# A change to a kernel

A Trainium2 kernel in Tile. Each change is traced through the code before it is run; then its result is given, and at the end why.

## The inputs

From the reference program:

~~~python
D_MODEL = 1024
BATCH = 1
SEQ = 512
DEPTH = 1
HEAD_DIM = 64
NSA_HEADS = 8
NSA_KV_GROUPS = 2
NSA_HPG = NSA_HEADS // NSA_KV_GROUPS
RWKV_HEADS = 8
D_NSA = NSA_HEADS * HEAD_DIM
D_RWKV = RWKV_HEADS * HEAD_DIM
D_MIX = D_NSA + D_RWKV
D_KV = NSA_KV_GROUPS * HEAD_DIM
CMP_BLOCK = 32
CMP_STRIDE = 16
CMP_HIDDEN = 128
SEL_BLOCK = 64
SEL_TOPN = 16
WINDOW = 512
Q_BLOCK = 128
N_BUCKETS = 32
MAX_DISTANCE = 128
LORA_W = 64
LORA_A = 64
LORA_G = 128
D_FF = 2816
CONV_W = 3
NORM_EPS = 1e-6
GN_EPS = 64e-5
NEG_INF = -1e30
FORCE_SCORE = 1e9
NSA_SPLITS = (D_NSA, D_KV, D_KV, D_KV, D_KV, D_KV, D_KV, 3 * NSA_HEADS)
RWKV_SPLITS = (D_RWKV, D_RWKV, D_RWKV, LORA_W, LORA_A, LORA_G)
D_NSA_IN = sum(NSA_SPLITS)
D_RWKV_IN = sum(RWKV_SPLITS)
D_IN = D_NSA_IN + D_RWKV_IN
kernel_name = 'hymba_nsa_rwkv7_convffn'
_first_inputs = setup_inputs
_narrow_inputs = setup_inputs
~~~

The reference program's inputs, by name, type and shape:

~~~text
x: float32 [1, 512, 1024]
norm1_g: float32 [1, 1024]
w_in: float32 [1, 1024, 3096]
q_norm_g: float32 [1, 64]
k_norm_g: float32 [1, 3, 64]
cmp_pos: float32 [1, 2, 32, 64]
cmp_w1: float32 [1, 2, 2048, 128]
cmp_b1: float32 [1, 2, 128]
cmp_w2: float32 [1, 2, 128, 64]
cmp_b2: float32 [1, 2, 64]
rel_bias: float32 [32, 8]
rwkv_mu: float32 [1, 1792]
w0: float32 [1, 512]
w2: float32 [1, 64, 512]
a0: float32 [1, 512]
a2: float32 [1, 64, 512]
g2: float32 [1, 128, 512]
k_k: float32 [1, 512]
k_a: float32 [1, 512]
r_k: float32 [1, 8, 64]
ln_x_w: float32 [1, 512]
ln_x_b: float32 [1, 512]
w_out: float32 [1, 1024, 1024]
norm2_g: float32 [1, 1024]
ffn_up: float32 [1, 1024, 5632]
conv_w: float32 [1, 3, 5632]
conv_b: float32 [1, 5632]
ffn_down: float32 [1, 2816, 1024]
~~~

## The kernel

This version passes the check below. Parts that the changes do not touch are left out, as marked.

~~~python
import base64
import math
import zlib
from contextlib import ExitStack
import numpy as np
import concourse.bass as bass
import concourse.tile as tile
from concourse import mybir
from concourse._compat import with_exitstack
F32 = mybir.dt.float32
F32R = mybir.dt.float32r
AF = mybir.ActivationFunctionType
ALU = mybir.AluOpType
AX = mybir.AxisListType
T = 512
# ... lines 16 to 20 left out
for _n, _w in (("n1g", 8), ("n2g", 8), ("mu", 14), ("w0", 4), ("a0", 4), ("kk", 4), ("ka", 4), ("rk", 4),
               ("lnw", 4), ("lnb", 4), ("qg", 1), ("kg", 3), ("cb", 44), ("cw", 132)):
    FV[_n] = (_o, _w)
    _o += _w
# ... lines 25 to 31 stand in the diff
ORDER = [('nsa_take',),
         ('krv', 0),
         ('lora',),
# ... lines 35 to 39 left out
         ('nsa', 2, ('rw', 'py', 'ot', 'rp')),
# ... lines 41 to 49 left out
         ('nsa', 0, ('mm', 'ot', 'rp', 'rw')),
         ('nsa', 1, ('mm', 'rp', 'ot', 'rp')),
         ('norm',),
         ('v', 3),
         ('prep', 3),
# ... lines 55 to 64 stand in the diff
         ('key', 1, 0),
         ('query', 2),
         ('score', 1),
         ('attend', 0),
         ('key', 0, 1),
# ... lines 70 to 76 stand in the diff
         ('attend', 3),
         ('attend', 4),
         ('comp', 1),
# ... lines 80 to 102 left out
_TURNS = (
# ... lines 104 to 175 left out
    "a(n~fLy?x!;1mF2I_E&A=lyp76D;}~V^v-cT`F-ryJ6eyu)U8pbp!V;IqIQSAv@<+^w7y_g*0T#L|MHekd^EZGbx@tJio<n^HBV8%>O6UF<X$DK>"
    "gy1viZ5~gF8ZqOf|c`os(UIRIOD&IbzMCJ?vmd)s`FV13gagA$b%=iRq}nd&wj<z>|hRVXKZdW=e^uBz+do2tV+M4NhAr}`pp^EuH&)v#WD0kZ=X"
    "XxQCOyTeY#;UnQ87BfP44nDl^8Zf~hu>l`cQKeDG|ig8zQi%P8_M6z5-F=XfvlpZe|5rnXyC@ZPqgj|I<PH<SDvsj5_N8}O=)rpk^ZE!M$31K+^2"
    "l;lhu_qA>CK38*#>w=rL0K4yQYFGCLPJEu6*8R3q9PMMDXE|JC4Rg=7w2fam25UZi&uV$eR*Pf0p0{b*1O?62`=!+6?s-l_#Bs!TvU6l1>4A8rvA"
    "?@`zGGXp3byJ58!KbQRhz56e;O%qj3$@uGa2O*D3J>`fLioCuPP4~_|Nv;8z^qwa2;k#L+dL6@7pTY!j*8&)UAoRSXzdsSwWogb8)}a|KxSwu{wX"
    "|B4?5R>}$L^Z`?>6IjPEKvCGY5PHpm^#7w6n-sso1-TEE25tmt8;GXaF@hf}4Nn7K0k@!z?T5YK<s}RpFYh!=O9>(Qv+|p90ASH2KQ)xdfE3aD-d"
    "y%o9RC{Vc#8aG#=W8p#DwJRHAf6YVkX`b~Zk=v>WS4%72#KKD3f@wQBO?hiE1d+-yyGbT4-!c+zs~f>d>Jp>G>7Gk<#Ta-<>Mk_gxtY!$%5Og8lT"
    "9s3@5J7rT&+{eIki5(SN>Ho2tH+j@O7M<i;b*u0!Q-tEf@(@0`(I;)v@uadeTNG~hjXPY$S~y~J_PYcJ`vrlmv;b6%^Y?nhPIhiSSO-F31agL~iR"
    "GONz^C%70q<Ljyi_5&lu#lcoqg)Pj+xTmUXu|AgH%&nM|l<)9QHrp%eW+~-Ukr78(z0C}B>xM2;ujw`IrLJ#Yw!*rIPUP_agY&TNNqJIaW^OGp=g"
    "#&&#pjk%N7*P#?*F_-9T5<`Ul92FU=<||T-|kw=A6Y7RLO*X9S;-dIJ5g}U?X*;X7}H59;%1Tt%(Ouw=yH>#BLSbt!50+0i5CB>Fjvz6H7lGO<Yx"
    "<uG95r)|OKiP!)fBwdh)En!~;I=2o-+mm&XP5a;Lxe1vxXF;7}yJK>%1f~U?=IN}}gKEP6IssRb`G;=JT=c$<AL|bjC|3wRJp{=wz3Ea+ozfuV2Y"
    "M57_s_-SfV-NL_2J0pRJhx(XS8rNhZ-!5Q>u-Je?Yi5C?CyPic4;XshT!SPS)UWU>(q>lQ|h#MGTq>l7l-w*CQ`T0K@Dpr){LG8by}ghrPY9k-bV"
    "lZw7<MyrRtt{&s$3!kysO}dt1Y;g1fF6|K;M<Dcb)7F~bMV")
# ... lines 189 to 195 stand in the diff
    def new(self, ap, tag):
        self.tag[ap.tensor.name] = tag
        return ap
    def release(self, turns):
        turns = range(len(self.held)) if turns is None else turns
        assert sorted(turns) == list(range(len(self.held)))
        with self.tc.manual_schedule():
            for i in turns:
                self.held[i]()
        self.held = None
class _Eng:
    def __init__(self, eng, order, other=None):
        self._e, self._o, self._x = eng, order, other
# ... lines 209 to 218 left out
def hymba_kernel(ctx: ExitStack, tc: tile.TileContext, xT, wst, wf, wtA, wtB, wtC, fv, la, g2, relb, pos, cw1, cb1, cw2, cb2,
                 wout, fup, fdn, cc, bo, eye, oh, outT, tap=None, upto=99):
    nc = tc.nc
    order = _Order(tc)
    S, PE, SP = (_Eng(e, order) for e in (nc.scalar, nc.tensor, nc.sync))
    V, G = _Eng(nc.vector, order, nc.gpsimd), _Eng(nc.gpsimd, order, nc.vector)
    if tap is None:
        tap = lambda name, ap: None
    P = ctx.enter_context(tc.tile_pool(name="P", bufs=1))
    ps = ctx.enter_context(tc.tile_pool(name="ps", bufs=1, space=bass.MemoryType.PSUM))
    dram = ctx.enter_context(tc.tile_pool(name="dram", bufs=1, space=bass.MemoryType.DRAM))
    NH, NB2, NS = 35, 24, 8
    def T(shape, dt, tag, name, bufs):
        return order.new(P.tile(shape, dt, tag=tag, name=name, bufs=bufs), tag)
    def H(name, dt=F32):
        return T([128, 1024], dt, "H", name, NH)
    def t2(name, tag="t2"):
        return T([128, 528], F32, "w", name, NB2)
    def zz(name):
        return t2(name, "zz")
    def sm(name, n, tag="sm"):
        return T([128, 64], F32, "sm", name, NS)[:, :n]
    def PS(tag):
        return order.new(ps.tile([128, 512], F32, tag="ps", name=tag, bufs=8), "ps")
# ... lines 243 to 248 left out
        S.copy(out=hi[:, :n], in_=raw[:, :n])
# ... lines 250 to 259 left out
        PE.matmul(out, wh, xh, start=first, stop=False)
        PE.matmul(out, wh, xl, start=False, stop=False)
        PE.matmul(out, wl, xh, start=False, stop=last)
# ... lines 263 to 266 left out
    zcol = const([128, 1], F32, "zcol")
    S.activation(out=zcol, in_=wu[:, 0:1], func=AF.Identity)
    pwu = PS("wu")
    for _ in range(10):
        PE.matmul(pwu[:, 0:128], wu, wu, start=True, stop=True)
    def fvc(name, i=0, rows=slice(0, 128)):
        o, w = FV[name]
        return fvt[rows, o + i:o + i + 1]
# ... lines 275 to 278 left out
    SP.dma_start(cct, cc)
    def ccs(name):
        o, w = CC[name]
# ... lines 282 to 291 stand in the diff
    V.tensor_scalar(out=omm, in0=fvs("mu"), scalar1=-1.0, scalar2=1.0, op0=ALU.mult, op1=ALU.add)
    hka, omka, hw0, ha0 = (const([128, 4], F32, n) for n in ("hka", "omka", "hw0", "ha0"))
    for dst, n in ((hka, "ka"), (hw0, "w0"), (ha0, "a0")):
        V.tensor_scalar(out=dst, in0=fvs(n), scalar1=0.5, scalar2=None, op0=ALU.mult)
    V.tensor_scalar(out=omka, in0=hka, scalar1=-1.0, scalar2=1.0, op0=ALU.mult, op1=ALU.add)
    rstd = const([128, 4], F32, "rstd")
    rstdB = const([128, 512], F32, "rstdB")
    lat = T([128, 512], F32, "w", "lat", NB2)
    SP.dma_start(lat, la)
    LH = [T([128, 512], F32R, "w", n, NB2) for n in ("LHw", "LHa")]
    LL = T([128, 512], F32R, "w", "LL", NB2)
    TX = [T([128, 512], F32R, "w", n, NB2) for n in ("TXw", "TXa")]
    lrow = slice(0, 64), slice(64, 128)
# ... lines 305 to 307 left out
        V.tensor_tensor(out=LL[lrow[i]], in0=lat[lrow[i]], in1=LH[i][lrow[i]].bitcast(F32), op=ALU.subtract)
    g2t = T([128, 512], F32, "w", "g2t", NB2)
    SP.dma_start(g2t, g2)
    wcs = const([128, 4, 16], F32, "wcs")
    gates = const([128, 4, 8, 3], F32, "gates")
    SG = T([128, 512], F32, "w", "SG", NB2)
    def on(*op):
        return G if op in POOL else V
    def bc(ap, shape):
        return ap.broadcast_to(shape)
    def rstd_bcast(ss_sb, rs, rsB, tag):
        pst = PS(tag)
        for tt in range(4):
            PE.matmul(pst[:, tt:tt + 1], ss_sb[:, tt * 128:(tt + 1) * 128], ones, start=True, stop=True)
        V.tensor_scalar(out=rs, in0=pst[:, 0:4], scalar1=1.0 / 1024, scalar2=1e-6, op0=ALU.mult, op1=ALU.add)
        G.tensor_tensor(out=rs, in0=rs, in1=mhalf[:, 0:4], op=ALU.pow)
# ... lines 324 to 326 left out
        for tt in range(4):
# ... lines 328 to 331 left out
    X = []
    ssq = rstdB
    for kt in range(8):
# ... lines 335 to 341 left out
        S.activation(out=xh, in_=xr, func=AF.Identity, scale=fvc("n1g", kt))
        V.scalar_tensor_tensor(out=xl, in0=xr, scalar=fvc("n1g", kt), in1=xh.bitcast(F32), op0=ALU.mult,
                               op1=ALU.subtract)
        if kt == 0:
            S.activation(out=ssq, in_=xr, func=AF.Square)
        else:
            sq = t2("sq")[:, 0:512]
            S.activation(out=sq, in_=xr, func=AF.Square)
            G.tensor_tensor(out=ssq, in0=ssq, in1=sq, op=ALU.add)
        for half in range(2):
# ... lines 352 to 364 left out
    def shift_mix(f, out):
        p = proj_f(f)
        z = zz("z")
        V.tensor_tensor(out=z[:, 1:513], in0=p, in1=rstdB, op=ALU.mult)
        G.memset(z[:, 0:1], 0.0)
        zp = zz("zp")
        S.activation(out=zp[:, 0:512], in_=z[:, 0:512], func=AF.Copy, scale=fvc("mu", f))
# ... lines 372 to 374 left out
            b = b.rearrange("p (x y) -> p x y", y=out.shape[2])
        V.scalar_tensor_tensor(out=out, in0=a, scalar=omm[:, f:f + 1], in1=b, op0=ALU.mult, op1=ALU.add)
# ... lines 377 to 383 stand in the diff
        o.K, o.R = kr[:, 0:512], kr[:, 512:1024]
        shift_mix(2 + 3 * j, o.K)
        shift_mix(3 + 3 * j, o.R)
    def vproj(j):
        o = JJ[j]
        o.VV = H("VV")
        o.VVv = o.VV.rearrange("p (c s t) -> p c s t", c=16, s=2)
        G.memset(o.VVv[:, :, 0, :], 0.0)
# ... lines 392 to 407 stand in the diff
        lora2(pw, 0, j)
        sgw = t2("sgw")[:, 0:512]
        S.activation(out=sgw, in_=pw, func=AF.Tanh, scale=0.5, bias=hw0[:, j:j + 1])
        V.tensor_scalar(out=sgw, in0=sgw, scalar1=0.5, scalar2=0.5, op0=ALU.mult, op1=ALU.add)
        pa = PS("rp")
        lora2(pa, 1, j)
        a = t2("a")[:, 0:512]
        S.activation(out=a, in_=pa, func=AF.Tanh, scale=0.5, bias=ha0[:, j:j + 1])
        V.tensor_tensor_scan(out=sgw, data0=reset, data1=sgw, initial=0.0, op0=ALU.mult, op1=ALU.add)
        W = t2("W")
        Wv = W.rearrange(c16, c=16)
        G.memset(Wv[:, :, 0:1], 1.0)
        S.activation(out=Wv[:, :, 1:33], in_=sgw.rearrange(c16, c=16), func=AF.Exp, scale=-DEC)
        iW = t2("iW")[:, 0:512]
        S.activation(out=iW, in_=sgw, func=AF.Exp, scale=DEC)
        iW3 = iW.rearrange(c16, c=16)
        V.tensor_copy(wcs[:, j], Wv[:, :, 32])
        sq = t2("sqk")[:, 0:512]
        S.activation(out=sq, in_=K, func=AF.Square, scale=fvc("kk", j))
        pn = PS("rp")
        for tt in range(4):
            PE.matmul(pn[:, 2 * tt:2 * tt + 2], sq[:, tt * 128:(tt + 1) * 128], sel, start=True, stop=True)
        r8 = sm("r8", 8)
        V.tensor_scalar(out=r8, in0=pn[:, 0:8], scalar1=1e-24, scalar2=None, op0=ALU.max)
        G.tensor_tensor(out=r8, in0=r8, in1=mhalf[:, 0:8], op=ALU.pow)
        rb = t2("rbk")[:, 0:512]
        V.tensor_copy(rb.rearrange("p (h d) -> p h d", d=64),
                      bc(r8.rearrange("p (h o) -> p h o", o=1), [128, 8, 64]))
        pb = PS("rp")
        for tt in range(4):
            PE.transpose(out=pb[:, tt * 128:(tt + 1) * 128], in_=rb[:, tt * 128:(tt + 1) * 128], identity=ident)
        kkn = t2("kkn")[:, 0:512]
        V.scalar_tensor_tensor(out=kkn, in0=K, scalar=fvc("kk", j), in1=pb, op0=ALU.mult, op1=ALU.mult)
# ... lines 441 to 447 stand in the diff
                               op1=ALU.mult)
# ... lines 449 to 455 stand in the diff
        V.tensor_tensor(out=rl, in0=R, in1=rh.bitcast(F32), op=ALU.subtract)
        pbn = PS("rp")
        PE.matmul(pbn, bones, rh, start=True, stop=False)
        PE.matmul(pbn, bones, rl, start=False, stop=True)
        V.tensor_tensor(out=gr.bv[:, jj].rearrange(c16, c=16), in0=pbn.rearrange(c16, c=16), in1=VVv[:, :, 1, :],
                        op=ALU.mult)
        pt = PS("rp")
        for tt in range(4):
            PE.transpose(out=pt[:, tt * 128:(tt + 1) * 128], in_=Af[:, tt * 128:(tt + 1) * 128], identity=ident)
        S.copy(out=gr.At[:, jj], in_=pt.rearrange("p (a k) -> p a k", a=4))
        for half in range(2):
            pt = PS("rp")
# ... lines 468 to 474 stand in the diff
                            in0=BK[:, half * 512:half * 512 + 512].rearrange("p (c x) -> p c x", c=8),
                            in1=bc(Wv[:, 8 * half:8 * half + 8, 32:33], [128, 8, 64]), op=ALU.mult)
            pt = PS("rp")
# ... lines 478 to 497 stand in the diff
        Zd = dram.tile([2, 2, 16, 32, 32], F32, name=f"Zd{g}")
        Uh, Zh = H("U"), H("Z")
        for o in js:
            JJ[o].XT = H("XT").rearrange("p (h a x) -> p h a x", h=2, a=4)
        Ub = Uh.rearrange("p (s t) -> p s t", s=32)
        Zb, tmp = (Zh[:, i * 512:i * 512 + 512].rearrange("p (s t) -> p s t", s=16) for i in range(2))
# ... lines 504 to 510 stand in the diff
                p0 = 64 * par + 32 * c2
                SP.dma_start(Ub[p0:p0 + 32], Ld[c2].rearrange("s x t -> x s t"))
        for par in range(2):
# ... lines 514 to 529 stand in the diff
            V.tensor_tensor(out=tv, in0=bc(Zb[:, 0:r, jj:jj + 1], [128, r, n]),
                            in1=bc(Ub[:, jj:jj + 1, jj + 1:32], [128, r, n]), op=ALU.mult)
            V.tensor_tensor(out=Zb[:, 0:r, jj + 1:32], in0=Zb[:, 0:r, jj + 1:32], in1=tv, op=ALU.add)
        for par in range(2):
            SP.dma_start(Zd.rearrange("c j x (s e) t -> e (c j x) s t", e=2)[par], Zb[64 * par:64 * par + 64])
        for jj in range(2):
            o = JJ[js[jj]]
            xv = o.XT.rearrange("p h a x -> p (h a) x")
# ... lines 538 to 543 stand in the diff
            for tt in range(4):
# ... lines 545 to 652 stand in the diff
    post = const([128, 32], F32, "post")
    S.dma_start(post, pos)
    zt = zz("zt")[:, 0:512]
    G.memset(zt, 0.0)
# ... lines 657 to 661 left out
    def compress(kv):
        x2 = H("X2").rearrange("p (g t) -> p g t", g=2)
        p = proj_f(14 + kv)
        kz = zz("kz")[:, 0:512]
        V.tensor_tensor(out=kz, in0=p, in1=rstdB, op=ALU.mult)
# ... lines 667 to 679 left out
    def cmp_mlp():
# ... lines 681 to 690 left out
        c2 = t2("c2")
# ... lines 692 to 697 left out
        V.tensor_tensor(out=hx, in0=pc[:, 0:128], in1=cb1t, op=ALU.add)
        V.tensor_tensor(out=hu, in0=hx, in1=hx, op=ALU.mult)
        V.tensor_scalar(out=hu, in0=hu, scalar1=0.044715, scalar2=1.0, op0=ALU.mult, op1=ALU.add)
        V.tensor_tensor(out=hu, in0=hu, in1=hx, op=ALU.mult)
        S.activation(out=hu, in_=hu, func=AF.Tanh, scale=math.sqrt(2.0 / math.pi))
        V.scalar_tensor_tensor(out=hx, in0=hu, scalar=1.0, in1=hx, op0=ALU.add, op1=ALU.mult)
        V.tensor_scalar(out=hx, in0=hx, scalar1=0.5, scalar2=None, op0=ALU.mult)
        pt = PS("ot")
        PE.transpose(out=pt[:, 0:128], in_=hx, identity=ident)
        S.copy(out=hT, in_=pt[:, 0:128])
# ... lines 708 to 712 left out
        V.tensor_tensor(out=kcv, in0=pc2[0:64, 0:128], in1=cb2t, op=ALU.add)
        for kv in range(2):
            cmp_out(kv, kcv[:, kv * 64:kv * 64 + 64])
    def cmp_out(kv, kc):
        if kv == 0:
            sq, ss = sm("sqc", 64)[0:64], sm("ssc", 1)[0:64]
# ... lines 719 to 724 left out
            pt = PS("ot")
            PE.transpose(out=pt[:, 0:64], in_=kd.rearrange("p u d -> p (u d)"), identity=ident[0:64, 0:64])
            pv = pt[:, 0:64].rearrange("p (g c) -> p g c", g=2)
# ... lines 728 to 752 left out
    def nsa(ci, tags):
# ... lines 754 to 762 left out
        for tt in range(4):
# ... lines 764 to 766 left out
            sq = zz("sqn")
# ... lines 768 to 782 left out
            else:
                for br, a in ((0, 0), (1, 256)):
                    pv = p[:, a:a + 128].rearrange("p (g d) -> p g d", g=2)
# ... lines 786 to 791 left out
            V.tensor_reduce(out=ssq4[:, tt, o:o + nh], in_=sq[:, 0:nh * 64].rearrange("p (h d) -> p h d", d=64),
                            axis=AX.X, op=ALU.add)
    def nsa_norm():
        V.tensor_scalar(out=rq, in0=ssq4, scalar1=1.0 / 64, scalar2=1e-6, op0=ALU.mult, op1=ALU.add)
        for tt in range(4):
            G.tensor_tensor(out=rq[:, tt], in0=rq[:, tt], in1=mhalf[:, 0:12], op=ALU.pow)
        V.tensor_scalar(out=rq[:, :, 0:8], in0=rq[:, :, 0:8], scalar1=0.125, scalar2=None, op0=ALU.mult)
# ... lines 799 to 818 left out
    def keys(br, g):
        kd = zz("kdup")[:, 0:512].rearrange("p (a u d) -> p a u d", a=4, u=2)
        i = 8 + 2 * br + g
        G.tensor_tensor(out=kd, in0=bc(ksw[:, :, br, g * 64:g * 64 + 64].rearrange("p a (u d) -> p a u d", u=1),
                                       [128, 4, 2, 64]),
                        in1=bc(rq[:, :, i:i + 1].rearrange("p a (u d) -> p a u d", u=1), [128, 4, 2, 64]),
                        op=ALU.mult)
        pt = PS("rp")
        for tt in range(4):
            PE.transpose(out=pt[:, tt * 128:(tt + 1) * 128], in_=kd[:, tt].rearrange("p u d -> p (u d)"),
                         identity=ident)
        k2_ = H("K2", F32R).rearrange("p (z s) -> p z s", z=2)
        K2[br][g] = k2_
        S.activation(out=k2_[:, 0], in_=pt, func=AF.Identity, scale=fvc("kg", 1 + br))
        V.scalar_tensor_tensor(out=k2_[:, 1], in0=pt, scalar=fvc("kg", 1 + br), in1=k2_[:, 0].bitcast(F32),
                               op0=ALU.mult, op1=ALU.subtract)
    def queries(hp):
        q2_ = H("Q2", F32R).rearrange("p (h t) -> p h t", h=2)
        Q2[hp] = q2_
        for th in range(2):
# ... lines 839 to 844 left out
            pt = PS("rp")
# ... lines 846 to 855 left out
    def comp(g):
# ... lines 857 to 859 left out
        for h4 in range(4):
# ... lines 861 to 865 left out
        V.tensor_tensor(out=Lt, in0=pc, in1=BC[0][:, g], op=ALU.add)
        pt = PS("rp")
# ... lines 868 to 873 left out
        V.tensor_reduce(out=m16, in_=ptv, axis=AX.X, op=ALU.max)
        V.tensor_tensor(out=Lv, in0=ptv, in1=bc(m16.rearrange("p (h o) -> p h o", o=1), [128, 16, 32]), op=ALU.subtract)
        S.activation(out=L, in_=L, func=AF.Exp)
        V.tensor_reduce(out=z16, in_=Lv, axis=AX.X, op=ALU.add)
        V.reciprocal(out=z16, in_=z16)
        z44 = z16.rearrange("p (a h) -> p a h", a=4)
        V.tensor_tensor(out=z44, in0=z44, in1=gates[:, :, 4 * g:4 * g + 4, 0], op=ALU.mult)
        V.tensor_tensor(out=z16[:, 0:4], in0=z16[:, 0:4], in1=bc(ccs("row"), [128, 4]), op=ALU.mult)
        on("pc", g).tensor_tensor(out=Lv, in0=Lv, in1=bc(z16.rearrange("p (h o) -> p h o", o=1), [128, 16, 32]),
                                  op=ALU.mult)
        pt = PS("rp")
        for qb in range(4):
            PE.transpose(out=pt[:, qb * 128:(qb + 1) * 128], in_=L[:, qb * 128:(qb + 1) * 128], identity=ident)
        S.copy(out=Pc[0][:, g], in_=pt)
        V.tensor_tensor(out=Pc[1][:, g], in0=pt, in1=Pc[0][:, g].bitcast(F32), op=ALU.subtract)
    def back(ap, n):
        return bass.AP(tensor=ap.tensor, offset=ap[:, n - 1:n].offset, ap=[ap.ap[0], [-1, n]])
    MNh, MNl, bias = [None] * 2, [None] * 2, [None] * 8
# ... lines 892 to 901 left out
        for h4 in range(4):
# ... lines 903 to 914 left out
        V.tensor_scalar(out=st[:, 4:8], in0=st[:, 0:4], scalar1=-1.0, scalar2=None, op0=ALU.mult)
        for h4 in range(4):
            S.activation(out=Es[h4], in_=Es[h4], func=AF.Exp, bias=st[:, 4 + h4:5 + h4], accum_out=st[:, 8 + h4:9 + h4])
        V.reciprocal(out=st[:, 0:4], in_=st[:, 8:12])
        V.tensor_tensor(out=st[:, 0:4], in0=st[:, 0:4], in1=gates[:, qb, 4 * g:4 * g + 4, 1 + br], op=ALU.mult)
        hn = 1 if n == 384 else 512 // n
        for h4 in range(0, 4, hn):
# ... lines 922 to 926 left out
    def values(g, qb, br, Es, ot):
        for kb in range(qb + 1):
            pt = PS("rp")
# ... lines 930 to 942 left out
        for h2 in range(2):
# ... lines 944 to 946 left out
        S.copy(out=MNh[g][:, :, qsl], in_=of)
        V.tensor_tensor(out=MNl[g][:, :, qsl], in0=of, in1=MNh[g][:, :, qsl].bitcast(F32), op=ALU.subtract)
# ... lines 949 to 967 left out
        S.activation(out=TH[0:64], in_=TH[0:64], func=AF.Tanh)
# ... lines 969 to 975 left out
        PE.matmul(out, LL[lrow[i], c], TX[i][lrow[i]], start=False, stop=True)
    def gate():
        shift_mix(1, SG)
        S.activation(out=SG, in_=SG, func=AF.Tanh, scale=0.5)
        V.tensor_scalar(out=SG, in0=SG, scalar1=0.5, scalar2=0.5, op0=ALU.mult, op1=ALU.add)
# ... lines 981 to 995 left out
    for m in range(8):
# ... lines 997 to 1005 left out
        V.tensor_tensor(out=x1[:, c], in0=p, in1=xr, op=ALU.add)
        S.activation(out=hh[:, c], in_=x1[:, c], func=AF.Identity, scale=fvc("n2g", m))
        V.scalar_tensor_tensor(out=hl[:, c], in0=x1[:, c], scalar=fvc("n2g", m), in1=hh[:, c].bitcast(F32),
                               op0=ALU.mult, op1=ALU.subtract)
        if m == 0:
            S.activation(out=ssq, in_=x1[:, c], func=AF.Square)
        else:
            sq = t2("sq2")[:, 0:512]
            S.activation(out=sq, in_=x1[:, c], func=AF.Square)
            G.tensor_tensor(out=ssq, in0=ssq, in1=sq, op=ALU.add)
        X1.append(x1[:, c])
        H2.append((hh[:, c], hl[:, c]))
# ... lines 1018 to 1024 stand in the diff
        for half in range(2):
            f = half * 22 + j
            p = PS(("mm", "rp", "rw")[j % 3])
            for kt, hi, lo in wtiles(fup[f], 0, 8):
                mm3(p, hi, lo, H2[kt][0], H2[kt][1], kt == 0, kt == 7)
            z = t2("zf")
            G.memset(z[:, 0:2], 0.0)
            V.tensor_tensor(out=z[:, 2:514], in0=p, in1=rstdB, op=ALU.mult)
            u = t2("uf")[:, 0:512]
            S.activation(out=u, in_=z[:, 2:514], func=AF.Identity, scale=fvc("cw", 3 * f + 2), bias=fvc("cb", f))
            V.scalar_tensor_tensor(out=u, in0=z[:, 1:513], scalar=fvc("cw", 3 * f + 1), in1=u, op0=ALU.mult, op1=ALU.add)
            V.scalar_tensor_tensor(out=u, in0=z[:, 0:512], scalar=fvc("cw", 3 * f), in1=u, op0=ALU.mult, op1=ALU.add)
            us.append(u)
        S.activation(out=us[1], in_=us[1], func=AF.Silu)
        V.tensor_tensor(out=us[0], in0=us[0], in1=us[1], op=ALU.mult)
        a = H("act", F32R)
        ah, al = a[:, 0:512], a[:, 512:1024]
        S.copy(out=ah, in_=us[0])
        V.tensor_tensor(out=al, in0=us[0], in1=ah.bitcast(F32), op=ALU.subtract)
        acts.append((ah, al))
    KG = ((0, 8), (8, 16), (16, 22))
    for mp in range(4):
        ms = (2 * mp, 2 * mp + 1)
        pq = {m: PS(("mm", "rp", "rw")[mp % 3]) for m in ms}
        seq = [(m, kg) for kg in KG for m in ms] if mp < 3 else [(m, kg) for m in ms for kg in KG]
        for m, (k0, k1) in seq:
            for k, hi, lo in wtiles(fdn[m], k0, k1):
                mm3(pq[m], hi, lo, acts[k][0], acts[k][1], k == 0, k == 21)
            if k1 == 22:
                n = 256 if m == 7 else 512
                for c in range(0, 512, n):
                    y = t2("y")[:, 0:n]
# ... lines 1057 to 1063 stand in the diff
    nf = np.maximum(n, 1).astype(np.float32)
    large = 16 + (np.log(nf / np.float32(16)) / np.float32(math.log(128 / 16)) * np.float32(16)).astype(np.int32)
    large = np.minimum(large, 31)
    return np.where(n < 16, n, large)
def _consts():
    if _CONST:
        return _CONST
    f = np.float32
    p = np.arange(128)
    cc = np.zeros((128, NCC), f)
    def put(name, a):
        o, w = CC[name]
        cc[:, o:o + w] = a
# ... lines 1077 to 1089 stand in the diff
    put("row", (p >= 31)[:, None])
    oh = np.zeros((33, NB), f)
    for i in range(NB):
        d = i - 527
        oh[_bucket(np.array(d)) if d >= 0 else 32, i] = 1.0
    _CONST.update(cc=cc, bo=bo, eye=np.concatenate([np.eye(32, dtype=f)[0::2], np.eye(32, dtype=f)[1::2]]).reshape(1, 1024), oh=oh)
    return _CONST
def _layout(I):
    c = np.ascontiguousarray
    def kt(w):
        return w.reshape(w.shape[0] // 128, 128, -1).transpose(1, 0, 2)
    def cols(v):
        return v.reshape(-1, 128).T
# ... lines 1103 to 1119 left out
    def put(name, a):
        o, n = FV[name]
        fv[:, o:o + n] = a
# ... lines 1123 to 1165 left out
~~~

## The check

Each version is built for the chip and then run in the instruction-level simulator with its race detector on. The run must end, and the outputs must be finite and agree with the reference within bounds. A version can fail by a data race, a semaphore race, a deadlock, NaN or inf, wrong values, a read of memory that it has not written, or a refusal by the build. The simulator fills memory that was never written with NaN and refuses most reads of bytes that still belong to an earlier tile. Tile gives a tile its slot at its first write; tiles of one tag take their slots in the order in which the code first writes them, while other ready work may be reordered; a deadlock over slots is found when the kernel is built. The race detector takes semaphore waits and drains, with what follows from them, as order. Queue order serves between TensorE's matmuls and transposes, except in the row-tile case below; on another engine it does not order a compute instruction's write after an earlier compute instruction's read, whatever the distance. It also counts as data races, when nothing orders them, two engines on one PSUM bank and 32-partition quadrant, reads included; two matmuls from different row tiles of one tiling mode into one bank and quadrant; and two Pool instructions in which different Q7 cores both read or both write the same 16 partitions, the cores being counted from each operand's start partition. A wait on an engine's compute instruction covers its earlier compute instructions. Most reads of SBUF or PSUM bytes last written under another tensor's name are refused, padding included.

## Change 1, to the kernel above

~~~diff
--- before.py
+++ after.py
@@ -25,7 +25,7 @@
 NFV = _o
 CC = {}
 _o = 0
-for _n, _w in (("ident", 128), ("mask", 128), ("reset", 512), ("sel", 2), ("ones", 1), ("row", 1)):
+for _n, _w in (("ident", 128), ("mask", 64), ("reset", 512), ("sel", 2), ("ones", 1), ("row", 1)):
     CC[_n] = (_o, _w)
     _o += _w
 NCC = _o
@@ -55,10 +55,10 @@
          ('pos',),
          ('query', 1),
          ('query', 0),
-         ('chain', 0),
          ('key', 0, 0),
          ('query', 3),
          ('inv', 1),
+         ('chain',),
          ('key', 1, 1),
          ('comp', 0),
          ('score', 0),
@@ -70,7 +70,6 @@
          ('score', 2),
          ('attend', 1),
          ('score', 3),
-         ('chain', 1),
          ('attend', 2),
          ('score', 4),
          ('score', 5),
@@ -189,7 +188,7 @@
 TURNS = np.frombuffer(zlib.decompress(base64.b85decode(_TURNS)), np.int16)
 TURNS = (TURNS + np.arange(len(TURNS))).tolist()
 FULL = True
-SWAP = {2051, 3596, 2580, 1048, 25, 3611, 28, 540, 3105, 36, 3629, 2607, 48, 3123, 1592, 570, 2621, 3647, 2113, 2114, 2115, 2116, 2117, 2118, 1607, 1096, 585, 2120, 2121, 2123, 2124, 2125, 2631, 2128, 2129, 2130, 2131, 2132, 2133, 2134, 2135, 2136, 2137, 2138, 91, 2139, 2140, 2141, 2142, 2143, 2144, 2145, 2146, 1124, 2147, 2148, 615, 2149, 2150, 1130, 2152, 2153, 2154, 1134, 2155, 1136, 2161, 2669, 1139, 2164, 2165, 2166, 2167, 120, 1656, 2168, 123, 2169, 2170, 2171, 2172, 2173, 2174, 3211, 3213, 1678, 3214, 1684, 149, 152, 2676, 673, 1188, 178, 181, 2745, 2747, 2749, 193, 1734, 2248, 3277, 207, 210, 722, 723, 724, 1236, 727, 1240, 2771, 1759, 3296, 3297, 2278, 236, 239, 752, 1776, 2287, 251, 1791, 1792, 2823, 1800, 784, 1297, 2321, 1818, 1312, 1826, 299, 2860, 1327, 820, 3381, 1342, 2879, 2880, 1864, 2380, 1357, 2902, 345, 347, 350, 2399, 1889, 2401, 867, 868, 869, 3431, 1898, 1387, 1899, 878, 880, 884, 885, 886, 887, 1402, 891, 3452, 895, 896, 897, 898, 900, 1935, 912, 914, 915, 916, 918, 919, 2969, 925, 926, 927, 928, 1445, 2477, 1460, 3008, 3142, 1475, 3524, 979, 3027, 3028, 3539, 2007, 2008, 476, 1505, 994, 3047, 3560, 1013, 3575, 3068, 510, 2559}
+SWAP = set()
 class _Order:
     def __init__(self, tc):
         self.tc, self.tag, self.held = tc, {}, []
@@ -282,10 +281,9 @@
         return cct[:, o:o + w]
     ident, ones, sel, reset = ccs("ident"), ccs("ones"), ccs("sel"), ccs("reset")
     bones = const([128, 128], F32R, "bones")
-    braw = T([128, 128], F32, "sw", "braw", 2)
+    braw = t2("braw")[:, 0:128]
     SP.dma_start(braw, bo)
     S.copy(out=bones, in_=braw)
-    maskv = ccs("mask").rearrange("p (ar x) -> p ar x", ar=2)
     mhalf = const([128, 16], F32, "mhalf")
     G.memset(mhalf, -0.5)
     omm = const([128, 14], F32, "omm")
@@ -377,7 +375,8 @@
     class J:
         pass
     JJ, GG = [J() for _ in range(4)], [J() for _ in range(2)]
-    c16 = "p (c t) -> p c t"
+    c16, q8 = "p (c t) -> p c t", "p (q c t) -> p q c t"
+    UV = []
     def krv(j):
         o = JJ[j]
         kr = H("KR")
@@ -392,16 +391,17 @@
         shift_mix(4 + 3 * j, o.VVv[:, :, 1, :])
     def prep(j):
         o, gr, jj = JJ[j], GG[j // 2], j % 2
+        if j == 0:
+            UV[:] = [H("UV").rearrange("p (e j k) -> p e j k", e=2, j=4) for _ in range(4)]
         if jj == 0:
-            gr.UV = [H("UV").rearrange("p (c j k) -> p c j k", c=4, j=2) for _ in range(2)]
             gr.At = H("At").rearrange("p (j a k) -> p j a k", j=2, a=4)
-            gr.AV = H("AV").rearrange("p (a j k) -> p a j k", a=4, j=2)
-            gr.Sb = H("Sb").rearrange("p (c j x) -> p c j x", c=4, j=2)
             gr.bv = H("bv").rearrange("p (j t) -> p j t", j=2)
-        o.AR = H("AR").rearrange("p (c a t) -> p c a t", c=16, a=2)
+        AR = H("AR")
+        o.AR = AR.rearrange("p (c x) -> p c x", c=16)
+        o.ARa = bass.AP(tensor=AR.tensor, offset=AR.offset, ap=[AR.ap[0], [128, 8], [96, 2], [1, 32]])
+        o.ARr = AR.rearrange("p (q x) -> p q x", q=8)[:, :, 32:96].rearrange("p q (c t) -> p q c t", c=2)
         o.BKt = H("BKt").rearrange("p (c k) -> p c k", c=8)
-        o.Ma = H("Ma").rearrange("p (h c x) -> p h c x", h=2, c=8)
-        o.Mr = H("Mr").rearrange("p (h c x) -> p h c x", h=2, c=8)
+        o.M = H("M").rearrange("p (h c x) -> p h c x", h=2, c=8)
         BK = H("BK")
         K, R, VV, VVv = o.K, o.R, o.VV, o.VVv
         pw = PS("rp")
@@ -441,7 +441,7 @@
         Af = t2("Af")[:, 0:512]
         V.scalar_tensor_tensor(out=Af.rearrange(c16, c=16), in0=kkn.rearrange(c16, c=16), scalar=-1.0,
                                in1=Wv[:, :, 0:32], op0=ALU.mult, op1=ALU.mult)
-        S.copy(out=o.AR[:, :, 0, :], in_=Af.rearrange(c16, c=16))
+        S.copy(out=o.ARa, in_=Af.rearrange(q8, q=8, c=2))
         V.scalar_tensor_tensor(out=kkn, in0=a, scalar=1.0, in1=kkn, op0=ALU.add, op1=ALU.mult)
         BKv = BK.rearrange("p (c s t) -> p c s t", c=16, s=2)
         V.scalar_tensor_tensor(out=BKv[:, :, 0, :], in0=kkn.rearrange(c16, c=16), scalar=0.5, in1=iW3, op0=ALU.mult,
@@ -449,7 +449,8 @@
         S.activation(out=a, in_=a, func=AF.Identity, scale=hka[:, j:j + 1], bias=omka[:, j:j + 1])
         on("ka", j).tensor_tensor(out=K, in0=K, in1=a, op=ALU.mult)
         on("k", j).tensor_tensor(out=BKv[:, :, 1, :], in0=K.rearrange(c16, c=16), in1=iW3, op=ALU.mult)
-        on("r", j).tensor_tensor(out=o.AR[:, :, 1, :], in0=R.rearrange(c16, c=16), in1=Wv[:, :, 1:33], op=ALU.mult)
+        on("r", j).tensor_tensor(out=o.ARr, in0=R.rearrange(q8, q=8, c=2),
+                                 in1=Wv[:, :, 1:33].rearrange("p (q c) t -> p q c t", c=2), op=ALU.mult)
         V.scalar_tensor_tensor(out=R, in0=R, scalar=fvc("rk", j), in1=K, op0=ALU.mult, op1=ALU.mult)
         rh, rl = T([128, 512], F32R, "w", "rh", NB2), T([128, 512], F32R, "w", "rl", NB2)
         S.copy(out=rh, in_=R)
@@ -468,7 +469,9 @@
             for q in range(4):
                 PE.transpose(out=pt[:, q * 128:(q + 1) * 128],
                              in_=VV[:, half * 512 + q * 128:half * 512 + q * 128 + 128], identity=ident)
-            S.copy(out=gr.UV[half][:, :, jj], in_=pt.rearrange("p (a k) -> p a k", a=4))
+            for u in range(2):
+                S.copy(out=UV[2 * half + u][:, :, j],
+                       in_=pt[:, u * 256:u * 256 + 256].rearrange("p (a k) -> p a k", a=2))
         for half in range(2):
             src = t2("BKh")[:, 0:512]
             on("bkh", j, half).tensor_tensor(out=src.rearrange("p (c x) -> p c x", c=8),
@@ -478,20 +481,18 @@
             for q in range(4):
                 PE.transpose(out=pt[:, q * 128:(q + 1) * 128], in_=src[:, q * 128:(q + 1) * 128], identity=ident)
             S.copy(out=o.BKt[:, half * 4:half * 4 + 4], in_=pt.rearrange("p (a k) -> p a k", a=4))
-        for half in range(2):
-            pis = [PS("rp") for _ in range(2)]
-            for q in range(4):
-                cp = 4 * half + q
+        pis = [PS("rp") for _ in range(2)]
+        for cp in range(8):
+            for c2 in range(2):
                 for h2 in range(2):
                     rows = slice(64 * h2, 64 * h2 + 64)
-                    PE.matmul(pis[h2][:, q * 128:(q + 1) * 128].rearrange("p (a c t) -> p a c t", a=2, c=2),
-                              BK[rows, cp * 128:(cp + 1) * 128],
-                              o.AR[rows, 2 * cp:2 * cp + 2].rearrange("p c a t -> p a c t"), start=True, stop=True)
-            for h2 in range(2):
-                piv = pis[h2].rearrange("p (q a x) -> p a q x", q=4, a=2)
-                for ar, M in ((0, o.Ma), (1, o.Mr)):
-                    V.tensor_tensor(out=M[:, h2, 4 * half:4 * half + 4], in0=piv[:, ar],
-                                    in1=bc(maskv[:, ar:ar + 1], [128, 4, 64]), op=ALU.mult)
+                    c = slice(cp * 128 + c2 * 64, cp * 128 + c2 * 64 + 64)
+                    PE.matmul(pis[h2][64 * c2:64 * c2 + 64, cp * 64:cp * 64 + 64], BK[rows, c], AR[rows, c],
+                              start=True, stop=True)
+        for h2 in range(2):
+            V.tensor_tensor(out=o.M[:, h2], in0=pis[h2].rearrange("p (c x) -> p c x", c=8),
+                            in1=bc(ccs("mask").rearrange("p (o x) -> p o x", o=1), [128, 8, 64]), op=ALU.mult)
+    AVh = []
     def inverse(g):
         js, gr = (2 * g, 2 * g + 1), GG[g]
         Ld = dram.tile([2, 32, 32, 32], F32, name=f"Ld{g}")
@@ -504,7 +505,7 @@
         for c2 in range(2):
             for jj in range(2):
                 SP.dma_start(Ld[c2].rearrange("s (j x) t -> s j x t", j=2)[:, jj],
-                             JJ[js[jj]].Ma[64 * c2:64 * c2 + 32, :, :, 32 * c2:32 * c2 + 32].rearrange(
+                             JJ[js[jj]].M[64 * c2:64 * c2 + 32, :, :, 32 * c2:32 * c2 + 32].rearrange(
                                  "p h c t -> p (h c) t"))
         for par in range(2):
             for c2 in range(2):
@@ -514,16 +515,18 @@
             SP.dma_start(Zh[64 * par:64 * par + 64, 0:512], eye[:, par * 512:par * 512 + 512].broadcast_to([64, 512]))
         for j in js:
             G.memset(JJ[j].XT, 0.0)
+        AV = H("AVi").rearrange("p (j a k) -> p j a k", j=2, a=4)
         for jj in range(2):
             o = JJ[js[jj]]
             pav = PS("rw")
-            for tt in range(4):
+            for cp in range(8):
                 for h2 in range(2):
-                    for e in range(2):
-                        cp = 2 * tt + e
-                        PE.matmul(pav[64 * e:64 * e + 64, tt * 128 + h2 * 64:tt * 128 + h2 * 64 + 64], o.Ma[:, h2, cp],
-                                  gr.UV[cp // 4][:, cp % 4, jj, h2 * 64:h2 * 64 + 64], start=True, stop=True)
-            S.copy(out=gr.AV[:, :, jj], in_=pav.rearrange("p (a x) -> p a x", a=4))
+                    for c2 in range(2):
+                        r, q = slice(64 * c2, 64 * c2 + 64), 64 * (cp % 2) + 32 * c2
+                        PE.matmul(pav[q:q + 32, cp // 2 * 128 + h2 * 64:cp // 2 * 128 + h2 * 64 + 64],
+                                  o.M[r, h2, cp, 32 * c2:32 * c2 + 32],
+                                  UV[cp // 2][r, cp % 2, js[jj], h2 * 64:h2 * 64 + 64], start=True, stop=True)
+            S.copy(out=AV[:, jj], in_=pav.rearrange("p (a x) -> p a x", a=4))
         for jj in range(31):
             r, n = jj // 2 + 1, 31 - jj
             tv = tmp[:, 0:r, 0:n]
@@ -538,6 +541,8 @@
             for c4 in range(4):
                 src = Zd[c4 % 2, jj].rearrange("(x e) s t -> e s x t", e=2)[c4 // 2]
                 SP.dma_start(xv[32 * c4:32 * c4 + 32, :, 32 * c4:32 * c4 + 32], src)
+        if not AVh:
+            AVh[:] = [H("AV").rearrange("p (c j v) -> p c j v", c=4, j=4) for _ in range(2)]
         for jj in range(2):
             o = JJ[js[jj]]
             pg = PS("rw")
@@ -545,108 +550,108 @@
                 for h2 in range(2):
                     PE.matmul(pg[64 * h2:64 * h2 + 64, tt * 128:(tt + 1) * 128],
                               gr.At[:, jj, tt, h2 * 64:h2 * 64 + 64], o.XT[:, h2, tt], start=True, stop=True)
-            S.copy(out=o.AR[:, :, 0, :], in_=pg.rearrange(c16, c=16))
+            S.copy(out=o.ARa, in_=pg.rearrange(q8, q=8, c=2))
             pg = PS("rw")
-            for tt in range(4):
+            for cp in range(8):
                 for h2 in range(2):
-                    PE.matmul(pg[:, tt * 128 + h2 * 64:tt * 128 + h2 * 64 + 64], o.XT[:, h2, tt],
-                              gr.AV[:, tt, jj, h2 * 64:h2 * 64 + 64], start=True, stop=True)
-            S.copy(out=gr.AV[:, :, jj], in_=pg.rearrange("p (a x) -> p a x", a=4))
-        G.memset(gr.Sb, 0.0)
-    def chain(g):
-        js, gr = (2 * g, 2 * g + 1), GG[g]
-        oo = [JJ[j] for j in js]
-        gr.MRh, gr.MRl = (H(n, F32R).rearrange("p (j t) -> p j t", j=2) for n in ("MRh", "MRl"))
-        for t in (gr.MRh, gr.MRl):
-            V.tensor_copy(t[:, 0, 0:1], zcol)
-        h4, w2 = "p (h v) -> p h v", "p (j v) -> p j v"
-        py = None
-        def step(c):
+                    PE.matmul(pg[64 * h2:64 * h2 + 64, cp * 64:cp * 64 + 64],
+                              o.XT[:, h2, cp // 2, cp % 2 * 64:cp % 2 * 64 + 64],
+                              AV[:, jj, cp // 2, h2 * 64:h2 * 64 + 64], start=True, stop=True)
+            for u in range(2):
+                S.copy(out=AVh[u][:, :, js[jj]], in_=pg[:, u * 256:u * 256 + 256].rearrange("p (c v) -> p c v", c=4))
+    def chain():
+        j4, w2 = "p (j v) -> p j v", "p (j v) -> p j v"
+        for gr in GG:
+            gr.MRh, gr.MRl = (H(n, F32R).rearrange("p (j t) -> p j t", j=2) for n in ("MRh", "MRl"))
+            for t in (gr.MRh, gr.MRl):
+                V.tensor_copy(t[:, 0, 0:1], zcol)
+        ring = H("S").rearrange("p (i j v) -> p i j v", i=4, j=4)
+        uy, Y = {}, None
+        def head(c):
             cp, c2 = c // 2, c % 2
-            r4 = slice(32 * (c % 4), 32 * (c % 4) + 32)
-            r2 = slice(64 * c2, 64 * c2 + 64)
-            ru = slice(64 * c2, 64 * c2 + 32)
-            cur, nxt = c % 4, (c + 1) % 4
-            uv = gr.UV[cp // 4][:, cp % 4]
+            uy[c] = p = PS("rw")
             if c:
-                pu = PS("rw")
-                for jj in range(2):
-                    PE.matmul(pu[r4, jj * 128:(jj + 1) * 128], oo[jj].AR[:, c, 0, :], gr.Sb[:, cur, jj],
-                              start=True, stop=True)
-                V.tensor_tensor(out=uv[ru], in0=pu[r4, 0:256].rearrange(w2, j=2), in1=gr.AV[r4, c // 4], op=ALU.add)
+                for j in range(4):
+                    for h2 in range(2):
+                        r = slice(64 * h2, 64 * h2 + 64)
+                        PE.matmul(p[r, j * 64:j * 64 + 64], JJ[j].AR[r, c], ring[r, c % 2, j], start=(j == 0), stop=True,
+                                  skip_group_check=True)
+            for h2 in range(2):
+                r = slice(64 * h2 + 32 * c2, 64 * h2 + 32 * c2 + 32)
+                out = UV[cp // 2][64 * c2:64 * c2 + 32, cp % 2, :, h2 * 64:h2 * 64 + 64]
+                av = AVh[cp // 4][r, cp % 4]
+                if c:
+                    V.tensor_tensor(out=out, in0=p[r, 0:256].rearrange(j4, j=4), in1=av, op=ALU.add)
+                else:
+                    V.tensor_copy(out, av)
+        def tail(c):
+            cp, c2, p = c // 2, c % 2, uy[c]
+            r = slice(64 * c2, 64 * c2 + 64)
+            if c:
+                G.tensor_tensor(out=ring[:, 2 + c % 2], in0=ring[:, c % 2], in1=bc(wcs[:, :, c:c + 1], [128, 4, 64]), op=ALU.mult)
+            for j in range(4):
+                for h2 in range(2):
+                    PE.matmul(p[64 * h2:64 * h2 + 64, 256 + j * 64:256 + j * 64 + 64], JJ[j].BKt[r, cp, h2 * 64:h2 * 64 + 64],
+                              UV[cp // 2][r, cp % 2, j, h2 * 64:h2 * 64 + 64], start=(c == 0 and j == 0), stop=True,
+                              skip_group_check=True)
+            pv, nxt = p[:, 256:512].rearrange(j4, j=4), ring[:, (c + 1) % 2]
+            if c:
+                V.tensor_tensor(out=nxt, in0=ring[:, 2 + c % 2], in1=pv, op=ALU.add)
             else:
-                V.tensor_copy(uv[ru], gr.AV[r4, 0])
-            if c == 15:
-                return
-            sw = T([128, 128], F32, "sw", "sw", 2)
+                V.tensor_copy(nxt, pv)
+        def y(c):
+            cp, c2, p = c // 2, c % 2, uy.pop(c)
+            r = slice(64 * c2, 64 * c2 + 64)
+            for j in range(4):
+                for h2 in range(2):
+                    PE.matmul(p[64 * h2:64 * h2 + 64, j * 64:j * 64 + 64], JJ[j].M[r, h2, cp],
+                              UV[cp // 2][r, cp % 2, j, h2 * 64:h2 * 64 + 64], start=False, stop=True, skip_group_check=True)
+            Yv = Y[32 * (c % 4):32 * (c % 4) + 32, 0:512].rearrange("p (j h v) -> p j h v", j=4, h=2)
+            for h2 in range(2):
+                r = slice(64 * h2 + 32 * (1 - c2), 64 * h2 + 32 * (1 - c2) + 32)
+                S.copy(out=Yv[:, :, h2], in_=p[r, 0:256].rearrange(j4, j=4))
+        def norm(yc, tt):
+            ycv = yc.rearrange("p (h v) -> p h v", h=8)
+            m8, v8 = sm("m8", 8, "smg"), sm("v8", 8, "smg")
+            V.tensor_reduce(out=m8, in_=ycv, axis=AX.X, op=ALU.add)
+            V.tensor_scalar(out=m8, in0=m8, scalar1=-1.0 / 64, scalar2=None, op0=ALU.mult)
+            V.tensor_tensor(out=ycv, in0=ycv, in1=bc(m8.rearrange("p (h o) -> p h o", o=1), [128, 8, 64]), op=ALU.add)
+            sq = t2("ysq")[:, 0:512]
+            S.activation(out=sq, in_=yc, func=AF.Square)
+            V.tensor_reduce(out=v8, in_=sq.rearrange("p (h v) -> p h v", h=8), axis=AX.X, op=ALU.add)
+            V.tensor_scalar(out=v8, in0=v8, scalar1=1.0 / 64, scalar2=64e-5, op0=ALU.mult, op1=ALU.add)
+            G.tensor_tensor(out=v8, in0=v8, in1=mhalf[:, 0:8], op=ALU.pow)
+            on("ys", tt).tensor_tensor(out=ycv, in0=ycv, in1=bc(v8.rearrange("p (h o) -> p h o", o=1), [128, 8, 64]), op=ALU.mult)
+            pt, pq = PS("py"), PS("py")
+            tsl = slice(tt * 128, (tt + 1) * 128)
+            for j in range(4):
+                PE.transpose(out=pt[:, j * 128:(j + 1) * 128], in_=yc[:, j * 128:(j + 1) * 128], identity=ident)
+            for j in range(4):
+                PE.matmul(pq[:, j * 128:(j + 1) * 128], g2t[:, j * 128:(j + 1) * 128], SG[:, tsl], start=True, stop=True)
+            y1 = t2("yn")[:, 0:512].rearrange("p (j t) -> p j t", j=4)
+            for j in range(4):
+                S.activation(out=y1[:, j], in_=pt[:, j * 128:(j + 1) * 128], func=AF.Identity, scale=fvc("lnw", j),
+                             bias=fvc("lnb", j))
+            for g in range(2):
+                on("bv", g).tensor_tensor(out=y1[:, 2 * g:2 * g + 2], in0=y1[:, 2 * g:2 * g + 2], in1=GG[g].bv[:, :, tsl],
+                                          op=ALU.add)
+            V.tensor_tensor(out=y1, in0=y1, in1=pq.rearrange("p (j t) -> p j t", j=4), op=ALU.mult)
+            for g in range(2):
+                S.copy(out=GG[g].MRh[:, :, tsl], in_=y1[:, 2 * g:2 * g + 2])
+                on("mrl", g).tensor_tensor(out=GG[g].MRl[:, :, tsl], in0=y1[:, 2 * g:2 * g + 2],
+                                           in1=GG[g].MRh[:, :, tsl].bitcast(F32), op=ALU.subtract)
+        for c in range(16):
+            head(c)
             if c:
-                for h2 in range(2):
-                    rr = slice(64 * h2, 64 * h2 + 64)
-                    G.tensor_tensor(out=sw[rr, 0:128].rearrange(w2, j=2), in0=gr.Sb[rr, cur, :, rr],
-                                    in1=bc(wcs[rr, 2 * g:2 * g + 2, c:c + 1], [64, 2, 64]), op=ALU.mult)
-            pd = PS("rw")
-            for jj in range(2):
-                PE.matmul(pd[:, jj * 128:(jj + 1) * 128], oo[jj].BKt[r2, cp], uv[r2, jj], start=True, stop=True)
-            pdv = pd[:, 0:256].rearrange(w2, j=2)
-            for h2 in range(2):
-                rr = slice(64 * h2, 64 * h2 + 64)
-                if c:
-                    V.tensor_tensor(out=gr.Sb[rr, nxt, :, rr], in0=sw[rr, 0:128].rearrange(w2, j=2),
-                                    in1=pdv[rr, :, rr], op=ALU.add)
-                else:
-                    V.tensor_copy(gr.Sb[rr, nxt, :, rr], pdv[rr, :, rr])
-        def y(py, cp):
-            e = cp % 2
-            for h in range(4):
-                PE.matmul(py[64 * e:64 * e + 64, h * 64:(h + 1) * 64], oo[h // 2].Mr[:, h % 2, cp],
-                          gr.UV[cp // 4][:, cp % 4, h // 2, (h % 2) * 64:(h % 2) * 64 + 64], start=(h == 0), stop=False,
-                          skip_group_check=True)
-            for c in (2 * cp, 2 * cp + 1):
-                if c == 0:
-                    continue
-                r4 = slice(32 * (c % 4), 32 * (c % 4) + 32)
-                for jj in range(2):
-                    PE.matmul(py[r4, jj * 128:(jj + 1) * 128], oo[jj].AR[:, c, 1, :], gr.Sb[:, c % 4, jj],
-                              start=False, stop=True, skip_group_check=True)
-        def norm(py, tt):
-            yv = py[:, 0:256].rearrange(h4, h=4)
-            m8, v8 = sm("m8", 4, "smg"), sm("v8", 4, "smg")
-            V.tensor_reduce(out=m8, in_=yv, axis=AX.X, op=ALU.add)
-            V.tensor_scalar(out=m8, in0=m8, scalar1=-1.0 / 64, scalar2=None, op0=ALU.mult)
-            yb = t2("yb", "t2g")
-            yc, sq = yb[:, 0:256], yb[:, 256:512]
-            ycv = yc.rearrange(h4, h=4)
-            V.tensor_tensor(out=ycv, in0=yv, in1=bc(m8.rearrange("p (h o) -> p h o", o=1), [128, 4, 64]), op=ALU.add)
-            for h in range(4):
-                S.activation(out=sq[:, h * 64:(h + 1) * 64], in_=ycv[:, h], func=AF.Square, accum_out=v8[:, h:h + 1])
-            V.tensor_scalar(out=v8, in0=v8, scalar1=1.0 / 64, scalar2=64e-5, op0=ALU.mult, op1=ALU.add)
-            G.tensor_tensor(out=v8, in0=v8, in1=mhalf[:, 0:4], op=ALU.pow)
-            V.tensor_tensor(out=ycv, in0=ycv, in1=bc(v8.rearrange("p (h o) -> p h o", o=1), [128, 4, 64]), op=ALU.mult)
-            pt = py
-            tsl = slice(tt * 128, (tt + 1) * 128)
-            for jj in range(2):
-                PE.transpose(out=pt[:, jj * 128:(jj + 1) * 128], in_=yc[:, jj * 128:(jj + 1) * 128], identity=ident)
-            for jj in range(2):
-                j = js[jj]
-                PE.matmul(pt[:, 256 + jj * 128:256 + (jj + 1) * 128], g2t[:, j * 128:(j + 1) * 128], SG[:, tsl],
-                          start=True, stop=True)
-            y1 = t2("yn", "t2g")[:, 0:256].rearrange(w2, j=2)
-            for jj in range(2):
-                S.activation(out=y1[:, jj], in_=pt[:, jj * 128:(jj + 1) * 128], func=AF.Identity,
-                             scale=fvc("lnw", js[jj]), bias=fvc("lnb", js[jj]))
-            on("bv", g).tensor_tensor(out=y1, in0=y1, in1=gr.bv[:, :, tsl], op=ALU.add)
-            V.tensor_tensor(out=y1, in0=y1, in1=pt[:, 256:512].rearrange(w2, j=2), op=ALU.mult)
-            S.copy(out=gr.MRh[:, :, tsl], in_=y1)
-            on("mrl", g).tensor_tensor(out=gr.MRl[:, :, tsl], in0=y1, in1=gr.MRh[:, :, tsl].bitcast(F32), op=ALU.subtract)
-        for cp in range(8):
-            step(2 * cp)
-            step(2 * cp + 1)
-            if cp % 2 == 0:
-                if cp:
-                    norm(py, cp // 2 - 1)
-                py = PS("py")
-            y(py, cp)
-        norm(py, 3)
+                if c % 4 == 1:
+                    Y = t2("Y")[:, 0:512]
+                y(c - 1)
+                if c % 4 == 0:
+                    norm(Y, c // 4 - 1)
+            if c < 15:
+                tail(c)
+        y(15)
+        norm(Y, 3)
     Vc = const([128, 2, 4, 128], F32R, "Vc")
     K2c = const([128, 608], F32R, "K2c")
     K2v = K2c[:, 96:608].rearrange("p (g z c) -> p g z c", g=2, z=2)[:, :, :, 0:32]
@@ -1018,7 +1023,7 @@
     rstd2 = const([128, 4], F32, "rstd2")
     rstd_bcast(ssq, rstd2, rstdB, "py")
     if not FULL:
-        order.release(TURNS)
+        order.release(None)
     acts = []
     for j in range(22):
         us = []
@@ -1057,7 +1062,7 @@
                     V.tensor_tensor(out=y, in0=pq[m][:, c:c + n], in1=X1[m][:, c:c + n], op=ALU.add)
                     SP.dma_start(outT[:, m, c:c + n], y)
     if FULL:
-        order.release(TURNS)
+        order.release(None)
 _CONST = {}
 def _bucket(d):
     n = np.maximum(d, 0)
@@ -1077,13 +1082,11 @@
     put("ident", np.eye(128))
     bo = (p[:, None] // 64 == p[None] // 64).astype(f)
     c2, bk, s = p // 64, (p // 32) % 2, p % 32
-    m = np.zeros((128, 2, 2, 32), f)
-    for ar in range(2):
-        for c in range(2):
-            t = np.arange(32)
-            ok = (s[:, None] < t[None]) if ar == 0 else (s[:, None] <= t[None])
-            m[:, ar, c] = ok & (c2[:, None] == c)
-    put("mask", m.reshape(128, 128))
+    m = np.zeros((128, 2, 32), f)
+    t = np.arange(32)
+    for z in range(2):
+        m[:, z] = np.where((c2 == z)[:, None], s[:, None] < t[None], s[:, None] <= t[None])
+    put("mask", m.reshape(128, 64))
     put("reset", (np.arange(512) % 32 != 0)[None])
     put("sel", p[:, None] // 64 == np.arange(2)[None])
     put("ones", 1.0)
~~~

### Trace

1. Hunks in order.
- `CC`: "mask" shrinks from 128 to 64 columns, and the host mask is rebuilt as [128, 2, 32].
- `ORDER`: the two `chain` entries become one `('chain',)` after `('inv', 1)`.
- `SWAP = set()`, and both releases become `release(None)`: written order under `manual_schedule`.
- `braw` moves from tag "sw" to tag "w".
- `prep`: four global `UV` tiles on tag "H"; `AR` is re-laid through `ARa` and `ARr`; `Ma` and `Mr` merge into `M`; `pis` is written by 64×64 matmuls.
- `inverse`: new `AVi` and `AVh`; `pav` is written by K=64, M=32 matmuls; the second `pg` is re-laid.
- `chain`: rewritten as `head`, `tail`, `y` and `norm`, with `ring` in an "H" tile and one PSUM tile per chunk.

2. `AR` layout. `ARa` has steps [128,8], [96,2], [1,32]. Inside each 128-column block it covers columns 0–31 (c2=0) and 96–127 (c2=1). `ARr` covers 32–95. Chunk 2q therefore holds [a, r] and chunk 2q+1 holds [r, a]. The last element is 7·128+96+31 = 1023, inside the row. All 1024 columns are written before the `pis` matmuls. The mask gives slot z the strict test where `c2 == z`, which is the a slot in both parities, so it matches the layout.

3. `pis`. The operand rows are `slice(64*h2, 64*h2+64)`, so the row tile is h2, and the bank is `pis[h2]`.
- cp=0: (c2,h2)=(0,0) writes `pis[0][0:64, 0:64]`; (0,1) writes `pis[1][0:64]`; (1,0) writes `pis[0][64:128]`; (1,1) writes `pis[1][64:128]`.
- cp=7 ends at column 512.

Each bank sees a single row tile. Every matmul has `start=True` and nothing accumulates. Both banks are full before the masked multiply into `M`.

4. `pav` in `inverse`. The lines are `r, q = slice(64 * c2, 64 * c2 + 64), 64 * (cp % 2) + 32 * c2` and output `pav[q:q + 32, ...]`. The operands `o.M[r, ...]` and `UV[..][r, ...]` start at partition 64·c2, so the row tile is c2. One bank takes both row tiles. Do they meet in a quadrant?
- cp even: c2=0 gives q=0, c2=1 gives q=32.
- cp odd: c2=0 gives q=64, c2=1 gives q=96.

Quadrants 0 and 2 always take row tile 0; quadrants 1 and 3 always take row tile 64. No quadrant is shared, and the rule as the check states it is per bank and quadrant. Coverage is four quadrants × 512 columns. The u rows of `UV` are read here before `head` writes them. They come from the transposed `VV`, whose slot 0 is zeroed by `G.memset(o.VVv[:, :, 0, :], 0.0)`. `UV[..][:, :, j]` is written in `prep(j)`, and `('prep', 3)` precedes `('inv', 1)`.

5. Second `pg`. Both operands use all 128 partitions (`o.XT[:, h2, ...]`, `AV[:, jj, ...]`), so there is no row tiling. The output `pg[64*h2:.., cp*64:..]` fills the bank. Its partitions are h2·64 + c2·32 + t, which is what `head` reads as `AVh[cp // 4][r, cp % 4]`. `AVh[u][:, :, j]` is complete after both inverses.

6. `head(c)`. The row tile is h2 and the output partitions are `p[r]` with the same r.
- Row tile 0 writes quadrants 0–1 and row tile 64 writes quadrants 2–3, so `head` alone is clean.
- `start=(j == 0)` clears the bits once per half; j=1..3 overwrite disjoint columns.
- The add has one SBUF input (`av`) and one PSUM input, both on partitions r.
- c=1 reads `ring[r, 1]`, written by `tail(0)` through `nxt = ring[:, 1]`. c=2 reads slot 0, written by `tail(1)`.

7. `tail(c)` and `y(c)` on the same bank `p`. Here `r = slice(64 * c2, 64 * c2 + 64)`, so the row tile is c2, while the output half is h2. All of these are K=64, M=64, the same tiling mode as `head`. On bank `uy[c]`:
- c=0: there are no `head` matmuls; `tail` and `y` both use row tile 0. One row tile only.
- c=1: `head` writes quadrants 0–1 from row tile 0; `tail(1)` and `y(1)` write quadrants 0–1 (h2=0) from row tile 64.
- c=2: `head` writes quadrants 2–3 from row tile 64; `tail(2)` and `y(2)` write them (h2=1) from row tile 0.
- c=15: as c=1, with `y` only.

From c=1 on, two row tiles write one bank and quadrant. The Trainium skill, "PSUM — Partial Sum Buffer", states that software must synchronise different row tiles on one bank. Queue order does not count for this pair.

8. Does a semaphore chain order them? For c=1:
- The add for h2=0 reads `p[32:64, 0:256]`, written by the `head` matmuls (j=0..3, h2=0), so it waits on TensorE through (3,0). It writes `UV[0][64:96, 1, :, 0:64]`.
- The first `tail(1)` matmul (j=0, h2=0) reads `UV[0][64:128, 1, 0, 0:64]`, so it waits on that add.
- It is therefore ordered after every `head` write to quadrants 0–1.

For c=2 the conflicting half is h2=1. The add reads `p[64:96]` and waits through matmul (3,1). The `tail` matmul (0,1) reads the `UV` columns 64–127 which that add wrote. The earlier (0,0) matmul uses row tile 0 on quadrants 0–1, the same as `head`. `y(c)` is issued after those waits and reads the same `UV` bytes; for c=15 that read supplies the wait directly. The suspicion closes through `out = UV[...]`.

9. Accumulation bits, at c=1.
- `head` clears the bank's bits on all four quadrants and sets columns 0–255.
- `tail` with `start=False` overwrites columns 256–511.
- `y` adds onto columns 0–255.

At c=0, `tail` starts at j=0 for each half, and `y(0)` finds columns 0–255 clear and overwrites them. `y` copies rows 32·(1−c2), the r slot by step 2. `y(c)` writes over columns that the adds in `head` read; these are tracked accesses to one tile.

10. `Y`. It is allocated at c=1, 5, 9 and 13. `y(0..3)` fill partitions 0, 32, 64 and 96; then `norm(Y, 0)` runs at c=4, before the new `Y` at c=5. `y(15)` precedes `norm(Y, 3)`. The Pool multiply in `tail` has all operands starting at partition 0, and `ring[:, 2 + c % 2]` is written before the add reads it.

11. Slots. With `release(None)` instructions are released in written order, so an instruction cannot take a slot that only a later instruction on the same engine frees.
- PSUM has 8 slots. `chain` holds at most `uy[c-1]`, `uy[c]`, `pt` and `pq`.
- Tag "H" at the start of `chain`: UV 4, AVh 2, AR/BKt/M 12, bv 2, MR 4, ring 1, which is 25.
- `ORDER` has queries 1, 0, 3 and key (0,0) before it, which brings the count to 29 of 35.
- During `inv 1`: UV 4, AR/BKt/M 12, bv 2, At 1, AVh 2, U/Z 2, XT 2, AVi 1, Q2/K2 4, which is about 30.
- Previously `ORDER` had the last use of group 0's `UV`, `AR`, `BKt` and `bv` before `inv 1`. Now they stay live.

Other "H" holders (the `X` tiles, NSA buffers, bias tiles) are in lines left out, so the total cannot be closed. Removing tag "sw" only frees SBUF.

12. Weighing. No printed line gives a certain fault. The riskiest new access is the pair of row tiles on `uy[c]`, closed by `tail` and `y` reading the `UV` rows that the `head` add writes. The next risk is `pav`, closed by `q = 64 * (cp % 2) + 32 * c2`. The open risk is a slot deadlock on "H", where the visible count leaves five or six slots spare. The forecast is a pass, with that deadlock as the main alternative.

Verdict before the run: it passes the check (chance of passing: 60 in 100).

### Result

The version passed the check.

## Why change 1 passed

A near version read memory that it had not written, or went out of bounds:

~~~text
RuntimeError: Attempt to read data for sbuf tensor AV_350 (id: 246) accessed memory that's potentially conflicting with
  - VV_251 (line 232, id: 170)
~~~

From that version to this one:

~~~diff
--- before.py
+++ after.py
@@ -56,5 +56,4 @@
          ('query', 1),
          ('query', 0),
-         ('chain',),
          ('key', 0, 0),
          ('query', 3),
~~~

The fragile place is `AVh`, now shared by both groups. The two tiles come from `H("AV")` in the first `inverse` call. Each call writes only its own two j slices: `S.copy(out=AVh[u][:, :, js[jj]], ...)`. `head` reads all four at once, since `av = AVh[cp // 4][r, cp % 4]` spans j=0..3. The slices j=2 and j=3 exist only after `inverse(1)`. The line that keeps this right is `('chain',)` standing after `('inv', 1)` in `ORDER`, with no earlier entry.

The near version had one more `('chain',)`, before `('key', 0, 0)` and so ahead of `('inv', 1)`. There half of each `AV` tile, 512 of 1024 columns, was unwritten and still held bytes of an earlier "H" tile. The message names that pair, `AV_350` against `VV_251`. It names no instruction; the read is likely `V.tensor_copy(out, av)` in `head(0)`. The rule is stated in the check: most reads of SBUF or PSUM bytes last written under another tensor's name are refused. The kernel before the change was safe because `gr.AV` was per group and `chain(g)` read only its own.

`pav`, and the bank `uy[c]` in `head`, each take two row tiles in one bank, on separate quadrants. The Trainium skill, "PSUM — Partial Sum Buffer", measured collisions per bank and quadrant but quotes the vendor as forbidding the shared bank. On a chip this is not run.

The trace in hindsight. Step 5 decided it ("complete after both inverses"), together with step 1's placing of `('chain',)` after `('inv', 1)`. Step 12 did not rank this read among the risks, although the near version broke there.

Step 8 has a false index, twice: "`UV[0][64:96, 1, :, 0:64]`" and "`UV[0][64:128, 1, 0, 0:64]`". For c=1, cp is 0, so `cp % 2` is 0. Writer and reader still meet on the same bytes, so the ordering holds.

Step 11's counts recompute to 25, 29 and 30 but omit holders in left-out lines; the pass settles that 35 slots suffice. Step 5 rested on the first `inverse` call, whose `ORDER` entry is left out. The pass settles steps 4, 6, 7 and 8 for the simulator only.

To carry over. When per-group tiles and consumers are merged into one shared tile and one consumer, list which call writes each slice, and check every `ORDER` entry of the consumer against the last of those writers.
